# A change to a kernel

A Trainium2 kernel in raw Bass. Each change is traced through the code before it is run; then its result is given, and at the end why.

## The inputs

From the reference program:

~~~python
D_MODEL = 1024
BATCH = 1
SEQ = 512
DEPTH = 2
CHUNK = 64
HEAD_DIM = 64
NORM_EPS = 1e-6
D_FF = 2816
A_HEADS = 4
A_LEFT_CHUNKS = 8
A_REL_PAST = 128
A_REL_SIZE = CHUNK + A_REL_PAST
B_HEADS = 4
B_CONV = 4
C_Q_HEADS = 8
C_KV_HEADS = 2
C_WINDOW = 128
C_WINDOW_CHUNKS = C_WINDOW // CHUNK
ROPE_THETA = 10000.0
N_BRANCH = 3
N_ADA = 9
A_W = A_HEADS * HEAD_DIM
B_W = B_HEADS * HEAD_DIM
C_QW = C_Q_HEADS * HEAD_DIM
C_KVW = C_KV_HEADS * HEAD_DIM
IN_SIZES = (A_W, A_W, A_W, 3 * B_W, B_W, B_HEADS, B_HEADS, C_QW, C_KVW, C_KVW, N_BRANCH * D_MODEL)
IN_TOTAL = 3 * A_W + 4 * B_W + 2 * B_HEADS + C_QW + 2 * C_KVW + N_BRANCH * D_MODEL
F32 = jnp.float32
kernel_name = 'hybrid_chunk_causal_encoder_block'
_drawn_inputs = setup_inputs
def setup_inputs(seed: int = 0) -> dict:
    key = jax.random.key(seed)
    ks = jax.random.split(key, 24)
    def nrm(k, shape, scale):
        return jax.random.normal(k, shape, jnp.float32) * scale
    def gain(k, shape):
        return 1.0 + 0.05 * jax.random.normal(k, shape, jnp.float32)
    dt = jnp.exp(jax.random.uniform(ks[12], (DEPTH, B_HEADS), jnp.float32, math.log(1e-3), math.log(1e-1)))
    return {
        'x': nrm(ks[0], (BATCH, SEQ, D_MODEL), 1.0),
        'c': nrm(ks[1], (BATCH, D_MODEL), 1.0),
        'ada_w': nrm(ks[2], (DEPTH, D_MODEL, N_ADA * D_MODEL), 0.5 * D_MODEL ** -0.5),
        'ada_b': nrm(ks[3], (DEPTH, N_ADA * D_MODEL), 0.1),
        'ffn1_norm_g': gain(ks[4], (DEPTH, D_MODEL)),
        'ffn1_w_in': nrm(ks[5], (DEPTH, D_MODEL, 2 * D_FF), D_MODEL ** -0.5),
        'ffn1_w_out': nrm(ks[6], (DEPTH, D_FF, D_MODEL), D_FF ** -0.5),
        'mix_norm_g': gain(ks[7], (DEPTH, D_MODEL)),
        'mix_w_in': nrm(ks[8], (DEPTH, D_MODEL, IN_TOTAL), D_MODEL ** -0.5),
        'a_rel_bias': nrm(ks[9], (DEPTH, A_HEADS, A_REL_SIZE), 0.5),
        'b_conv_w': nrm(ks[10], (DEPTH, B_CONV, 3 * B_W), B_CONV ** -0.5),
        'b_a_log': jnp.log(jax.random.uniform(ks[11], (DEPTH, B_HEADS), jnp.float32, 1.0, 16.0)),
        'b_dt_bias': dt + jnp.log(-jnp.expm1(-dt)),
        'b_norm_g': gain(ks[13], (DEPTH, HEAD_DIM)),
        'c_sinks': nrm(ks[14], (DEPTH, C_Q_HEADS), 1.0),
        'w_up_a': nrm(ks[15], (DEPTH, A_W, D_MODEL), A_W ** -0.5),
        'w_up_b': nrm(ks[16], (DEPTH, B_W, D_MODEL), B_W ** -0.5),
        'w_up_c': nrm(ks[17], (DEPTH, C_QW, D_MODEL), C_QW ** -0.5),
        'mix_w_out': nrm(ks[18], (DEPTH, D_MODEL, D_MODEL), D_MODEL ** -0.5),
        'ffn2_norm_g': gain(ks[19], (DEPTH, D_MODEL)),
        'ffn2_w_in': nrm(ks[20], (DEPTH, D_MODEL, 2 * D_FF), D_MODEL ** -0.5),
        'ffn2_w_out': nrm(ks[21], (DEPTH, D_FF, D_MODEL), D_FF ** -0.5),
        'final_norm_g': gain(ks[22], (D_MODEL,)),
    }
def setup_inputs(seed=0):
    import zlib
    import numpy as np
    out = dict(_drawn_inputs(seed))
    spreads = {}
    factors = {'ffn1_norm_g': 5.019,
     'mix_norm_g': 3.318,
     'a_rel_bias': 3.478,
     'b_norm_g': 6.765,
     'c_sinks': 46.651,
     'ffn2_norm_g': 5.062}
    for name, (base, spread) in spreads.items():
        noise = np.random.default_rng([zlib.crc32(name.encode()), seed]).standard_normal(out[name].shape)
        drawn = base * np.exp(spread * noise) if base else spread * noise
        out[name] = jnp.asarray(drawn.astype(out[name].dtype))
    for name, factor in factors.items():
        out[name] = (out[name] * factor).astype(out[name].dtype)
    return out
~~~

## The kernel

This version passes the check below. Parts that the changes do not touch are left out, as marked.

~~~python
from contextlib import ExitStack
import numpy as np
import concourse.bass as bass
from concourse import mybir
F32 = mybir.dt.float32
F32R = mybir.dt.float32r
ALU = mybir.AluOpType
ACT = mybir.ActivationFunctionType
AX = mybir.AxisListType
P = 128
D_MODEL, SEQ, DEPTH = 1024, 512, 2
CHUNK, HEAD = 64, 64
# ... lines 13 to 15 left out
TT = SEQ // P
NCH = SEQ // CHUNK
# ... lines 18 to 32 left out
HALVES_IN_TURN = (0, 2, 1, 3)
QUARTERS_IN_TURN = ((0, 0), (1, 1), (0, 1), (1, 0))
ACROSS = ((slice(0, 64), slice(64, 128)), (slice(64, 128), slice(0, 64)))
PAIRS = TT // 2
# ... lines 37 to 46 left out
    def __init__(self, sem, per_layer, credit=0):
        self.sem, self.per_layer, self.credit = sem, per_layer, credit
    def at(self, layer, n):
        return layer * self.per_layer + (n + self.credit)
def encoder_kernel(nc, a, out):
    ctx = ExitStack()
    with ctx:
        base = [16512]
        def place(name, shape, dt, at=None):
# ... lines 56 to 124 left out
        bp = place("bp", [P, 8, SEQ], F32, W0)
        intra = place("intra", [P, TT, 4, CHUNK], F32, W0 + 16384)
# ... lines 127 to 130 left out
        st = place("st", [P, NCH + 1, 2, HEAD], F32, A0 + 12288)
# ... lines 132 to 152 left out
        PS = ctx.enter_context(nc.psum_tensor("PS", [P, 8, SEQ], F32))
        gates_dram = nc.dram_tensor("gates_dram", (24, P, SEQ), F32, kind="Internal").ap()
        def sig(name, per_layer=0, credit=0):
            return Signal(ctx.enter_context(nc.semaphore(name)), per_layer, credit)
# ... lines 157 to 161 left out
        yl_done = sig("yl_done")
        ssq_all = sig("ssq_all")
        row_used = sig("row_used")
        shift_mm = sig("shift_mm")
        shift_done = sig("shift_done")
        scaled_out = sig("scaled_out")
        rstd_kept = sig("rstd_kept")
        consts_in = sig("consts_in")
        tables_in = sig("tables_in")
        cond_in = sig("cond_in")
        cond_done = sig("cond_done")
        layer_in = sig("layer_in", 16 * 5)
        x_in = [sig(f"x_in{j}") for j in range(KD // 2)]
        xn_done = sig("xn_done")
        first_mods = sig("first_mods")
        cond_k_in = sig("cond_k_in")
        mean_in = sig("mean_in")
        ada0_mm = sig("ada0_mm")
        ada0_in = [sig(f"ada0_in{j}") for j in range(ADA_LOTS)]
        ada_in = [sig(f"ada_in{j}") for j in range(2)]
        ada_step = sig("ada_step", ADA_LAYER, ADA_FIRST)
        mod_done = sig("mod_done", 3)
        gate_sum_done = sig("gate_sum_done", 3)
        gate_mods_done = sig("gate_mods_done", 3)
        mods_done = sig("mods_done", 3)
        bias_masked = sig("bias_masked", 1)
        norm_mm = sig("norm_mm", 3)
        rstd_mm = sig("rstd_mm", 3)
        root_done = sig("root_done", 3)
        rstd_done = sig("rstd_done", 3)
        t_done = sig("t_done", 24)
        uh_done = sig("uh_done", 24)
        ul_done = sig("ul_done", 24)
        silu_done = sig("silu_done", 44, 2)
        h_done = sig("h_done", 44, 2)
        hh_done = sig("hh_done", 44)
        hl_done = sig("hl_done", 44)
        x_done = sig("x_done", 40, 2)
        sq_done = sig("sq_done", 24)
        ssq_done = sig("ssq_done", 18)
        in_done = sig("in_done", 44, 4)
        ab_mm = sig("ab_mm", 1)
        ab_copied = sig("ab_copied", 1)
        ab_tr = sig("ab_tr", 1)
        gate_out = [sig(f"gate_out{j}", 16 * 12) for j in range(2)]
        gate_back = [sig(f"gate_back{j}", 16 * 3 * 4) for j in range(2)]
        conv_done = sig("conv_done", 6)
        conv_silu = sig("conv_silu", 6)
        conv_step = sig("conv_step", 18)
        l2_sq = sig("l2_sq", 4)
        l2_mm = sig("l2_mm", 4)
        l2_root = sig("l2_root", 4)
        l2_inv = sig("l2_inv", 4)
        qk_done = sig("qk_done", 4)
        ab_v = sig("ab_v", 7)
        ab_a = sig("ab_a", 7)
        gc_mm = sig("gc_mm", 1)
        gcb_mm = sig("gcb_mm", 2)
        eg_mm = sig("eg_mm", 2)
        bb_mm = sig("bb_mm", 2)
        kk_mm = sig("kk_mm", 2)
        tr_mm = sig("tr_mm", 4)
        diff_done = sig("diff_done", 2)
        decay_done = sig("decay_done", 2)
        eg_done = sig("eg_done", 2)
        mask_step = sig("mask_step", 4)
        lt_done = sig("lt_done", 2)
        tok_done = sig("tok_done", 4)
        qe_done = sig("qe_done", 2)
        ct_done = sig("ct_done", 12)
        u_done = sig("u_done", 12)
        tm_done = sig("tm_done", 10)
        y_mm = sig("y_mm", 12)
        y_done = sig("y_done", 10)
        z_mm = sig("z_mm", 10)
        uw_mm = sig("uw_mm", 2)
        uw_done = sig("uw_done", 2)
        settled = sig("settled")
        st_zero = sig("st_zero", 1)
        ws_mm = sig("ws_mm", 8)
# ... lines 242 to 248 stand in the diff
        on_mm = sig("on_mm", 2)
        on_root = sig("on_root", 2)
        on_step = sig("on_step", 6)
        ob_hi = sig("ob_hi", 2)
        ob_lo = sig("ob_lo", 2)
        rot_in = [sig("rot_in0", 16 * 4 * 3), sig("rot_in1", 16 * 4 * 2)]
        rot_step = sig("rot_step", 10)
        rope_done = sig("rope_done", 5)
        vt_mm = sig("vt_mm", 2)
        vt_done = sig("vt_done", 2)
        s_mm = sig("s_mm", 8)
        s_step = sig("s_step", 28)
        bias_done = sig("bias_done", 5)
        negmax_done = sig("negmax_done", 8)
        exp_done = sig("exp_done", 8)
        prob_done = sig("prob_done", 8)
        pt_mm = sig("pt_mm", 14)
        pt_done = sig("pt_done", 14)
        pv_mm = sig("pv_mm", 8)
        o_hi = sig("o_hi", 8)
        o_lo = sig("o_lo", 8)
        sig_done = sig("sig_done", 8)
        merge_step = sig("merge_step", 16)
        up_part = sig("up_part", 16)
        mg_part = sig("mg_part", 8)
        mg_used = sig("mg_used", 8, 2)
        mh_done = sig("mh_done", 8)
        ml_done = sig("ml_done", 8)
        out_ready = sig("out_ready")
        out_done = [sig(f"out_done{j}") for j in range(2)]
        block = ctx.enter_context(nc.Block())
        def half_columns(m, lv, which):
            return m[:, :, :].rearrange("p s (b two w) -> p (s b) two w", two=2, w=2 ** lv)[:, :, which, :]
        def half_bank(bank, lv):
            return PS[:, bank, 0:8 * HALF].rearrange("p (b w) -> p b w", w=2 ** lv)
        def norm_index(l, s):
            return 3 * l + s - 1
        def scaled_rows(s):
            return (hh, hl) if s == 2 else (uh, ul)
        def out_index(l, sub, half, d):
            return (0, 16, 24)[sub] + (8 * half if sub != 1 else 0) + d
        @block.sync
        def _(e):
            e.dma_start(ones_mean[:, :], a["ones_mean"]).then_inc(mean_in.sem, 16)
            e.dma_start(cond_k[:, :], a["c_k"]).then_inc(cond_k_in.sem, 16)
            for j in range(KD // 2):
                e.dma_start(x[:, 2 * j:2 * j + 2, :], a["x"][:, 2 * j:2 * j + 2, :]).then_inc(x_in[j].sem, 16)
            e.dma_start(ident_q[:, :], a["ident_q"]).then_inc(consts_in.sem, 16)
            for t, src in ((eps, "eps"), (ident, "ident"), (ada_b, "ada_b"), (final_g, "final_g")):
                e.dma_start(t[:, :], a[src]).then_inc(consts_in.sem, 16)
            e.dma_start(norm_g[:, :, :], a["norm_g"]).then_inc(consts_in.sem, 16)
            def ada_lot(lot):
                e.dma_start(ada0[:, lot, :, :, :], a["ada_first"][lot]).then_inc(ada0_in[lot].sem, 16)
            def load(l, m, j, src, K, norms=0):
                if norms and j < 2:
                    e.wait_ge(shift_mm.sem, norms)
                n = l * UNITS + (4 * m + j + 1)
                e.wait_ge(hi_ready.sem, n)
                e.wait_ge(lo_ready.sem, n)
                e.dma_start(raw[:, j, 0:K * P], src).then_inc(arrived[j].sem, 16)
            for l in range(DEPTH):
                def ffn(first, name):
                    m0 = first // RAW
                    for half, F in enumerate(F_HALF):
                        start = l == 0 and first == 0 and half == 0
                        if start:
                            for j in range(4):
                                if j < 2:
                                    ada_lot(j)
                                elif j == 2:
                                    for lot in range(2, ADA_LOTS):
                                        if lot == 4:
                                            e.dma_start(cond[:, :], a["c"].broadcast_to([P, KD * P]))\
                                                .then_inc(cond_in.sem, 16)
                                        ada_lot(lot)
                                load(0, 0, j, a[name + "_in"][j], KD)
                        elif half == 0:
                            for j in range(4):
                                load(l, m0, j, a[name + "_in"][l * 44 + j], KD)
                        norms = 0 if half or start else norm_index(l, first // SUB) + 1
# ... lines 329 to 392 left out
        def _(e):
# ... lines 394 to 524 left out
            def mixing(l):
# ... lines 526 to 554 left out
                for i, v in enumerate((uh, ul, uh, ul)):
                    for g in range(4):
                        k = g + 4 * (i // 2)
                        mm = e.matmul(PS[32 * g:32 * g + 32, 6, :], ab_w[:, k, :], v[:, k, :].bitcast(F32),
                                      start=i == 0, stop=i == 3, skip_group_check=True)
# ... lines 560 to 584 left out
                halves = (slice(0, 64), slice(64, 128))
                def run_decay(q):
                    if q:
                        e.wait_ge(tok_done.sem, tok_done.at(l, 2 * q))
                    for r in halves:
                        e.matmul(PS[r, 4 if q else 5, :], later_c[r, :],
                                 ident_c[r, :].unsqueeze(1).broadcast_to([64, 8, CHUNK]), start=True, stop=False,
                                 skip_group_check=True)
                    for ts in range(8):
                        t, s = 2 * q + ts // 4, ts % 4
                        for r in halves:
                            mm = e.matmul(PS[r, 4 if q else 5, ts * CHUNK:(ts + 1) * CHUNK],
                                          sc[r, 4 * t + s:4 * t + s + 1].broadcast_to([64, CHUNK]), tri_c[r, :],
                                          start=False, stop=True, skip_group_check=True)
                    mm.then_inc(gcb_mm.sem, 1)
                def decay_by_column(q):
                    if q:
                        e.wait_ge(diff_done.sem, diff_done.at(l, q + 1))
                    for tp in range(2):
                        for s in HALVES_IN_TURN:
                            par, pair = s // 2, s % 2
                            g = 4 * (2 * q + tp) + s
                            mm = e.matmul(PS[halves[par], 4 if q else 7, (2 * tp + pair) * P:(2 * tp + pair + 1) * P],
                                          sc[:, g:g + 1].broadcast_to([P, 64]), tri[:, :], start=True, stop=True)
                    mm.then_inc(eg_mm.sem, 1)
                def beta_and_products(q):
                    if q:
                        e.wait_ge(eg_done.sem, eg_done.at(l, q + 1))
                    for ts in range(8):
                        g = 16 + 4 * (2 * q + ts // 4) + ts % 4
                        for r in halves:
                            mm = e.matmul(PS[r, 4 if q else 6, ts * CHUNK:(ts + 1) * CHUNK],
                                          sc[r, g:g + 1].broadcast_to([64, CHUNK]), ident_c[r, :], start=True, stop=True)
                    mm.then_inc(bb_mm.sem, 1)
                    for x2 in range(2):
                        for tp in range(2):
                            for pair in range(2):
                                for par, c in QUARTERS_IN_TURN:
                                    r = halves[par]
                                    c0 = (2 * q + tp) * P + c * CHUNK
                                    o0 = (4 * x2 + 2 * tp + pair) * CHUNK
                                    mm = e.matmul(PS[halves[c], 2 + par, o0:o0 + CHUNK], bp[r, 2 + pair, c0:c0 + CHUNK],
                                                  bp[r, (2 if x2 == 0 else 0) + pair, c0:c0 + CHUNK],
                                                  start=True, stop=True)
                    mm.then_inc(kk_mm.sem, 1)
                def by_token(t):
                    if t % 2:
                        e.wait_ge(tok_done.sem, tok_done.at(l, t))
                    elif t:
                        e.wait_ge(lt_done.sem, lt_done.at(l, t // 2 + 1))
                    for y in range(4):
                        mm = e.transpose(PS[:, 4, y * P:(y + 1) * P], bp[:, 2 + y, t * P:(t + 1) * P], ident[:, :])
                    mm.then_inc(tr_mm.sem, 1)
                def squares(bank, lhs, rhs):
                    for ts in range(8):
                        for h in range(2):
                            r, o = halves[h], halves[h if rhs is None else 1 - h]
                            mm = e.matmul(PS[o, bank, ts * CHUNK:(ts + 1) * CHUNK], lhs[r, ts, :],
                                          ident_c[r, :] if rhs is None else rhs[r, ts, :], start=True, stop=True)
                    return mm
                def half_square(bank, lhs, rhs, lv, which, ts, h, across):
                    r, o = halves[h], halves[1 - h if across else h]
                    v = rhs[r, ts, :].rearrange("p (b two w) -> p b two w", two=2, w=2 ** lv)[:, :, which, :]
                    return e.matmul(PS[o, bank, ts * HALF:(ts + 1) * HALF].rearrange("p (b w) -> p b w", w=2 ** lv),
                                    lhs[r, ts, :], v, start=True, stop=True)
                def left_products(lv):
                    for ts in range(8):
                        for h in range(2):
                            mm = half_square(5, cT, Tm, lv, 0, ts, h, True)
                    return mm
                def updates(lv):
                    for ts in range(8):
                        for h in range(2):
                            mm = half_square(6, Ym[lv], Um, lv, 1, ts, h, False)
                        if lv < LEVELS - 1:
                            for h in range(2):
                                mm = half_square(7, Um, Ym[lv], lv, 0, ts, h, True)
                    return mm
                run_decay(0)
                beta_and_products(0)
                decay_by_column(0)
                by_token(0)
                gates(4)
                for q in range(PAIRS):
                    if q:
                        gates(2)
                    for lv in range(LEVELS):
                        g = LEVELS * q + lv
                        e.wait_ge(ct_done.sem, ct_done.at(l, g + 1))
                        if lv == 0:
                            if q:
                                e.wait_ge(uw_done.sem, uw_done.at(l, q))
                            else:
                                e.wait_ge(eg_done.sem, eg_done.at(l, 1))
                            squares(7, cT, None).then_inc(y_mm.sem, 1)
                        else:
                            e.wait_ge(tm_done.sem, tm_done.at(l, 5 * q + lv))
                            left_products(lv).then_inc(y_mm.sem, 1)
                        if q + 1 < PAIRS:
                            if lv == 2:
                                run_decay(q + 1)
                            if lv == 3:
                                decay_by_column(q + 1)
                            if lv == 4:
                                beta_and_products(q + 1)
                        if lv == 0 and q:
                            by_token(2 * q)
                        gates(GATES_Y[g])
                        if lv > 0:
                            e.wait_ge(y_done.sem, y_done.at(l, 5 * q + lv))
                            e.wait_ge(u_done.sem, u_done.at(l, g))
                            updates(lv).then_inc(z_mm.sem, 1)
                        gates(2)
                        if lv == 0:
                            by_token(2 * q + 1)
                    e.wait_ge(u_done.sem, u_done.at(l, LEVELS * (q + 1)))
                    e.wait_ge(tok_done.sem, tok_done.at(l, 2 * (q + 1)))
                    vb = v_beta[:, :, :, :].rearrange("p t s n -> p (t s) n")
                    kb = k_beta[:, :, :, :].rearrange("p t s n -> p (t s) n")
                    squares(5, Um, vb)
                    for tp in range(2):
                        for pair in range(2):
                            for c, par in QUARTERS_IN_TURN:
                                r, ts = halves[1 - c], 4 * tp + 2 * par + pair
                                mm = e.matmul(PS[halves[par], 6 + c, (2 * tp + pair) * CHUNK:(2 * tp + pair + 1) * CHUNK],
                                              kb[r, ts, :], Um[r, ts, :], start=True, stop=True)
                    mm.then_inc(uw_mm.sem, 1)
                gates(2)
# ... lines 713 to 718 stand in the diff
                        e.wait_ge(st_done.sem, st_done.at(l, n))
                    settle()
                    for s in HALVES_IN_TURN:
                        par, pair = s // 2, s % 2
                        r = slice(64 * par, 64 * par + 64)
# ... lines 724 to 729 stand in the diff
                    for s in HALVES_IN_TURN:
                        par, pair = s // 2, s % 2
                        mm = e.matmul(PS[64 * par:64 * par + 64, 4 + n % 2, pair * HEAD:(pair + 1) * HEAD],
# ... lines 733 to 757 stand in the diff
                        for h in (0, 4, 1, 5, 2, 6, 3, 7):
                            r = halves[h // 4]
                            mm = e.matmul(PS[:, h // 4, (h % 4) * P:(h % 4 + 1) * P], ct[h % 4][r, 0:P], ct[4][r, 0:P],
                                          start=True, stop=True)
                    else:
                        for j in range(4):
                            for kv, c in QUARTERS_IN_TURN:
                                q0 = t * P + c * CHUNK
                                mm = e.matmul(PS[halves[c], 2 * (t % 2) + kv, j * P:(j + 1) * P],
                                              ct[j][halves[kv], q0:q0 + CHUNK], ct[4][halves[kv], q0 - CHUNK:q0 + CHUNK],
                                              start=True, stop=True)
                    mm.then_inc(s_mm.sem, 1)
                def outputs_c(t):
                    if t == 0:
                        for kv in range(2):
                            mm = e.matmul(PS[halves[kv], 6, :], v_win[:, 0, 64 * kv:64 * kv + 64], pT[:, 2 * PT_AT[0] + kv, :],
                                          start=True, stop=True)
                    else:
                        for c in range(2):
                            v = v_win[:, t, :] if c else v_off[:, t - 1, :]
                            q0 = c * CHUNK
                            for kv in range(2):
                                mm = e.matmul(
                                    PS[halves[kv], 6, :].rearrange("p (a n) -> p a n", a=4)[:, :, q0:q0 + CHUNK],
                                    v[:, 64 * kv:64 * kv + 64],
                                    pT[:, 2 * PT_AT[t] + kv, :].rearrange("p (a n) -> p a n", a=4)[:, :, q0:q0 + CHUNK],
                                    start=True, stop=True)
                    mm.then_inc(pv_mm.sem, 1)
                gates(4)
                e.wait_ge(st_done.sem, st_done.at(l, NCH))
                for i in range(2):
                    e.wait_ge(on_sq.sem, on_sq.at(l, i + 1))
                    e.matmul(PS[:, 4 + i, :], same_chunk[:, :], sq[:, i, :], start=True, stop=True)\
                        .then_inc(on_mm.sem, 1)
                for t in range(TT):
                    mm = e.transpose(PS[:, 6, t * P:(t + 1) * P], ct[5][:, t * P:(t + 1) * P], ident[:, :])
                for t in range(TT - 1):
                    t0 = t * P + CHUNK
                    mm = e.transpose(PS[:, 3, t * P:(t + 1) * P], ct[5][:, t0:t0 + P], ident[:, :])
                mm.then_inc(vt_mm.sem, 1)
                e.wait_ge(in_done.sem, in_done.at(l, M_A))
                scores_c(0)
                proj_a(0)
                for t in range(TT):
                    if t == TT - 1:
                        gates(6)
                    else:
                        if t:
                            proj_a(2 * t)
                        if t == 0:
                            e.wait_ge(vt_done.sem, vt_done.at(l, 1))
                        elif t == 1:
                            e.wait_ge(bias_done.sem, bias_done.at(l, 1))
                        else:
                            e.wait_ge(exp_done.sem, exp_done.at(l, t))
                        scores_c(t + 1)
                        proj_a(2 * t + 1, range(0, 4 if t else 6))
                    if t == 0:
                        e.wait_ge(on_root.sem, on_root.at(l, 2))
                    else:
                        e.wait_ge(pt_done.sem, pt_done.at(l, t))
                    e.wait_ge(prob_done.sem, prob_done.at(l, t + 1))
                    for h in range(8):
                        mm = e.transpose(PS[:, 4 + h // 4, (h % 4) * P:(h % 4 + 1) * P],
                                         sco[:, h, (t % 2) * P:(t % 2 + 1) * P], ident[:, :])
                    mm.then_inc(pt_mm.sem, 1)
                    if t == TT - 1:
                        gates(2)
                    else:
                        proj_a(2 * t + 1, range(4 if t else 6, 8))
                    e.wait_ge(pt_done.sem, pt_done.at(l, t + 1))
                    if t >= 1:
                        e.wait_ge(o_lo.sem, o_lo.at(l, t))
                    outputs_c(t)
                def scores_a(t):
                    for h in range(4):
                        r = slice(64 * (h % 2), 64 * (h % 2) + 64)
                        mm = e.matmul(PS[:, h, 0:(t + 1) * P], pc[r, h // 2, t * P:(t + 1) * P],
                                      pc[r, 2 + h // 2, 0:(t + 1) * P], start=True, stop=True)
                    mm.then_inc(s_mm.sem, 1)
# ... lines 838 to 901 left out
        def steps(e, l, first, count, K, nxt, split, use, to_norm=False, deferred=None):
# ... lines 903 to 930 left out
        def _(e):
# ... lines 932 to 1001 left out
            def mixing(l):
# ... lines 1003 to 1044 left out
                for m in range(14):
                    if m == 13:
                        ab_nonlinear()
                    project(m, bp[:, m, :] if m < M_C else ct[m - M_C][:, :], m % 4)
                    if 2 <= m <= 7:
                        e.wait_ge(conv_done.sem, conv_done.at(l, m - 1))
                        e.activation(bp[:, m - 2, :], t_buf[:, m % 2, :], ACT.Silu).then_inc(conv_silu.sem, 1)
                    if 8 <= m <= 11:
# ... lines 1053 to 1056 left out
                        e.activation(sq[:, i % 2, :], bp[:, i, :], ACT.Square).then_inc(l2_sq.sem, 1)
# ... lines 1058 to 1067 left out
                def decays(q):
                    e.wait_ge(diff_done.sem, diff_done.at(l, q + 1))
                    if q:
                        e.wait_ge(lt_done.sem, lt_done.at(l, q))
                        e.wait_ge(qe_done.sem, qe_done.at(l, q))
# ... lines 1073 to 1077 left out
                for q in range(PAIRS):
                    for lv in range(LEVELS):
# ... lines 1080 to 1086 left out
                        if lv == 3 and q + 1 < PAIRS:
# ... lines 1088 to 1098 left out
                for c in range(2):
                    by_chunk = bp[:, 4:6, :].rearrange("p a n -> p (a n)").rearrange("p (u c n) -> p c u n", c=2, n=CHUNK)
# ... lines 1101 to 1103 left out
                for i in range(2):
                    e.activation(sq[:, i, :], bp[:, 4 + i, :], ACT.Square).then_inc(on_sq.sem, 1)
# ... lines 1106 to 1114 left out
                def normalised_hi(i):
                    e.wait_ge(on_step.sem, on_step.at(l, 3 * (i + 1)))
                    e.activation(oh[:, 2 + i, :], bp[:, 4 + i, :], ACT.Copy).then_inc(ob_hi.sem, 1)
# ... lines 1118 to 1245 left out
        def _(e):
# ... lines 1247 to 1308 left out
            def ada_unit(l, pair, j, u):
                e.wait_ge(ada_in[j].sem, l * (16 * ADA_LAYER // 2) + 16 * pair + 16)
                STT(out=ada_raw[:, j, :], in0=ada_raw[:, j, :], scalar=1.0, in1=cond[:, :], op0=ALU.mult, op1=ALU.mult,
                    accum_out=ada_sum[:, bass.ds(u, 1)]).then_inc(ada_step.sem, 1)
            def ada_main(l, pair, j):
                ada_unit(l, pair, j, l * ADA_LAYER + 2 * pair + (ADA_FIRST + j))
            def ada_next(l, pair, j):
                ada_unit(l, pair, j, l * -ADA_LAYER + 2 * pair + (ADA_LAYER - ADA_MAIN + j))
# ... lines 1317 to 1378 left out
            def mixing(l):
# ... lines 1380 to 1392 left out
                times_root(l, MIX, (0, 1), (bp[:, 0, :], bp[:, 1, :]))
                for m in range(14):
                    if m >= 10:
# ... lines 1396 to 1399 left out
                        STT(out=bp[:, i, :], in0=bp[:, i, :], scalar=HEAD ** -0.5 if i < 2 else 1.0,
# ... lines 1401 to 1411 left out
                    if m < 6:
# ... lines 1413 to 1415 left out
                        y, v = t_buf[:, m % 2, :], bp[:, m, :]
# ... lines 1417 to 1452 left out
                def products(q, x2, dst):
                    for par in range(2):
                        last = TTo(dst[:, :, 2 * par:2 * par + 2, :],
                                   PS[:, 2 + par, 256 * x2:256 * x2 + 256].rearrange("p (t a n) -> p t a n", t=2, a=2),
                                   tiles(dcy)[:, :, 2 * par:2 * par + 2, :], ALU.mult)
                    last.then_inc(mask_step.sem, 1)
                def within(q):
                    e.wait_ge(decay_done.sem, decay_done.at(l, q + 1))
                    e.wait_ge(kk_mm.sem, kk_mm.at(l, q + 1))
                    products(q, 1, intra[:, 2 * q:2 * q + 2, :, :])
# ... lines 1463 to 1467 left out
                def decayed_q(q):
# ... lines 1469 to 1471 left out
                    v = bp[:, 0:2, 2 * P * q:2 * P * (q + 1)].rearrange("p a (t n) -> p t a n", t=2)
                    TTo(v, v, eg[:, :, :, :], ALU.mult).then_inc(qe_done.sem, 1)
# ... lines 1474 to 1492 left out
                for q in range(PAIRS):
# ... lines 1494 to 1509 left out
                    for lv in range(LEVELS):
# ... lines 1511 to 1518 left out
                        if lv == LEVELS - 1 and q + 1 < PAIRS:
# ... lines 1520 to 1532 left out
                        if q + 1 < PAIRS:
# ... lines 1534 to 1539 left out
                e.memset(st[:, 0, :, :], 0.0).then_inc(st_zero.sem, 1)
                e.wait_ge(uw_done.sem, uw_done.at(l, PAIRS))
                e.wait_ge(qe_done.sem, qe_done.at(l, PAIRS))
                e.wait_ge(st_zero.sem, st_zero.at(l, 1))
                for n in range(NCH):
                    t, pb = n // 2, 64 * (n % 2)
                    e.wait_ge(ws_mm.sem, ws_mm.at(l, n + 1))
                    for par in range(2):
                        v = u_val[pb:pb + 64, t, 2 * par:2 * par + 2, :]
                        last = TTo(v, v, PS[pb:pb + 64, 2 + par, 0:2 * HEAD].rearrange("p (a n) -> p a n", a=2),
                                   ALU.subtract)
                    last.then_inc(vnew_done.sem, 1)
                    e.wait_ge(kv_mm.sem, kv_mm.at(l, n + 1))
                    if n >= 1:
                        e.wait_ge(st_done.sem, st_done.at(l, n))
                    for pair in range(2):
                        last = STT(out=st[:, n + 1, pair, :], in0=st[:, n, pair, :], scalar=egl[:, t, pair, n % 2:n % 2 + 1],
                                   in1=PS[:, 4 + n % 2, pair * HEAD:(pair + 1) * HEAD], op0=ALU.mult, op1=ALU.add)
# ... lines 1558 to 1562 left out
                def normalised(i):
# ... lines 1564 to 1566 left out
                    STT(out=bp[:, 4 + i, :], in0=bp[:, 4 + i, :], scalar=small[:, 8:9], in1=h32[:, i, :],
# ... lines 1568 to 1570 left out
                    TTo(bp[:, 4 + i, :], bp[:, 4 + i, :], bp[:, 6 + i, :], ALU.mult).then_inc(on_step.sem, 1)
                def normalised_lo(i):
                    e.wait_ge(ob_hi.sem, ob_hi.at(l, i + 1))
                    TTo(ol[:, 2 + i, :], bp[:, 4 + i, :], oh[:, 2 + i, :], ALU.subtract).then_inc(ob_lo.sem, 1)
# ... lines 1575 to 1800 left out
    same = q // CHUNK == c // CHUNK
# ... lines 1802 to 1832 left out
~~~

## The check

Each version is built for the chip and then run in the instruction-level simulator with its race detector on. The run must end, and the outputs must be finite and agree with the reference within bounds. A version can fail by a data race, a semaphore race, a deadlock, NaN or inf, wrong values, a read of memory that it has not written, or a refusal by the build. The simulator fills memory that was never written with NaN and refuses most reads of bytes that still belong to an earlier tile.

## Change 1, to the kernel above

~~~diff
--- before.py
+++ after.py
@@ -242,7 +242,6 @@
         vnew_done = sig("vnew_done", 8)
         kv_mm = sig("kv_mm", 8)
         st_done = sig("st_done", 8)
-        intra_mm = sig("intra_mm", 1)
         o_mm = sig("o_mm", 1)
         o_done = sig("o_done", 1)
         on_sq = sig("on_sq", 2)
@@ -713,6 +712,7 @@
                 e.wait_ge(st_zero.sem, st_zero.at(l, 1))
                 e.wait_ge(rope_done.sem, rope_done.at(l, 5))
                 e.wait_ge(uw_done.sem, uw_done.at(l, PAIRS))
+                e.wait_ge(qe_done.sem, qe_done.at(l, PAIRS))
                 for n in range(NCH):
                     t, pb = n // 2, 64 * (n % 2)
                     if n >= 1:
@@ -724,6 +724,13 @@
                         mm = e.matmul(PS[pb:pb + 64, 2 + par, pair * HEAD:(pair + 1) * HEAD],
                                       wT[r, pair, n * CHUNK:(n + 1) * CHUNK], st[r, n, pair, :], start=True, stop=True)
                     mm.then_inc(ws_mm.sem, 1)
+                    for s in HALVES_IN_TURN:
+                        par, pair = s // 2, s % 2
+                        r = halves[par]
+                        o0 = (TT * pair + n // 2) * CHUNK
+                        e.matmul(PS[r, 6 + n % 2, o0:o0 + CHUNK], st[r, n, pair, :],
+                                 bp[r, pair, n * CHUNK:(n + 1) * CHUNK], start=n < 2 and pair == 0, stop=False,
+                                 skip_group_check=True)
                     gates(1)
                     e.wait_ge(vnew_done.sem, vnew_done.at(l, n + 1))
                     settle()
@@ -733,25 +740,13 @@
                                       k_dec[pb:pb + 64, t, s, :], u_val[pb:pb + 64, t, s, :], start=True, stop=True)
                     mm.then_inc(kv_mm.sem, 1)
                     gates(1)
-                e.wait_ge(qe_done.sem, qe_done.at(l, PAIRS))
                 for t in range(TT):
                     for pair in range(2):
                         o0 = (TT * pair + t) * CHUNK
                         for c, par in QUARTERS_IN_TURN:
                             ts = 2 * par + pair
                             mm = e.matmul(PS[halves[par], 6 + c, o0:o0 + CHUNK], u_val[halves[c], t, ts, :],
-                                          intra[halves[c], t, ts, :], start=t == 0 and pair == 0, stop=True,
-                                     skip_group_check=True)
-                mm.then_inc(intra_mm.sem, 1)
-                e.wait_ge(intra_mm.sem, intra_mm.at(l, 1))
-                for n in range(NCH):
-                    for s in HALVES_IN_TURN:
-                        par, pair = s // 2, s % 2
-                        r = halves[par]
-                        o0 = (TT * pair + n // 2) * CHUNK
-                        mm = e.matmul(PS[r, 6 + n % 2, o0:o0 + CHUNK], st[r, n, pair, :],
-                                      bp[r, pair, n * CHUNK:(n + 1) * CHUNK], start=False, stop=True,
-                                      skip_group_check=True)
+                                          intra[halves[c], t, ts, :], start=False, stop=True, skip_group_check=True)
                 mm.then_inc(o_mm.sem, 1)
                 def scores_c(t):
                     if t == 0:
~~~

### Trace

1. Hunks in order.
 - Declarations: the semaphore `intra_mm` goes.
 - Before the state loop, the tensor queue gains `e.wait_ge(qe_done.sem, qe_done.at(l, PAIRS))`.
 - In the loop, after `ws_mm`, four matmuls per n take `st[r, n, pair, :]` and `bp[r, pair, ...]` into bank `6 + n % 2`, columns `o0:o0+64`, with `start=n < 2 and pair == 0` and no increment.
 - After the loop, the old `qe_done` wait goes. The `intra` products change from `start=t == 0 and pair == 0` to `start=False`. The `intra_mm` increment and wait and the whole state-times-query loop are removed. `o_mm` now sits on the last `intra` matmul.

2. Do the new and old products name the same elements? For n, the new o0 is (4*pair + n//2)*64 in bank 6 + n%2, partitions `halves[par]`. The `intra` side uses (4*pair + t)*64, bank 6 + c, `halves[par]`. With t = n//2 and c = n%2 these coincide: n=5, pair=1 gives bank 7, columns 384:448, and t=2, c=1, pair=1 gives the same. The last, n=7 and pair=1, ends at column 512, the edge of the bank. The expressions for `st` and `bp` are unchanged from the removed loop, so shapes are 64x64 in fp32.

3. Accumulate bits. `HALVES_IN_TURN` is 0, 2, 1, 3, so (par, pair) runs (0,0), (1,0), (0,1), (1,1). At n=0 the first two start in bank 6, on partitions 0-63 and then 64-127. Per the Trainium skill (PSUM page), a starting matmul clears the bits of its whole 2 KiB bank on the quadrants it writes, so these two clear bank 6 entirely, each in its own two quadrants.
 The pair 1 matmuls follow at column 256 with clear bits and overwrite. n=1 does the same in bank 7. At n=2, o0 is 64 and 320, start is false, and the bits are still clear, so it overwrites. n=4 and n=6 take columns 128/384 and 192/448.
 Can a later start erase a finished piece? Starts occur only at n=0 and n=1, each before any other piece of its bank and half. By n=7 every column of both banks has its bit set, and each `intra` matmul adds exactly once. The sum is the old one with its terms exchanged.

4. Who else holds banks 6 and 7 when n=0 writes them, far earlier than before? The previous writer is the last pair's w products, `PS[halves[par], 6 + c, ...]`, ending in `uw_mm`. The loop is preceded by `e.wait_ge(uw_done.sem, uw_done.at(l, PAIRS))`. The copying code is not printed, but the first ws matmul reads `wT`, the product of those banks, under that same wait. The triangular code also reuses bank 7 in `squares(7, cT, None)` after `uw_done.at(l, q)`. So the wait stands for evacuation of these banks.
 Inside the loop, printed accesses use banks 2 and 3 (ws, the vector subtract) and 4 and 5 (kv, the vector update). None use 6 or 7. `gates(1)` is not printed. Gates already run between `updates`, which write 6 and 7, and `gates(4)` runs after `o_mm` while 6 and 7 hold unread output, which shows them keeping off these banks in the neighbouring phases.

5. Reads of `st`. At n=0 the queue has waited `st_zero`; at n>=1 it waits `st_done.at(l, n)`, which covers the vector write of `st[:, n, ...]`. While slot n is read, the vector engine writes slot n+1. Slots do not overlap, so no write-after-read arises within the loop. The next reuser has `o_mm`, whose matmul is later in queue order than every `st` read; the skill's TensorE page gives matmuls program-order completion, so the increment covers the unmarked ones.

6. Reads of `bp[:, 0:2]`. The vector engine scales them in place with `TTo(v, v, eg...)` and increments `qe_done`, once per pair. The moved wait asks for both before the first read.
 Could the earlier wait lock up? The vector queue itself waits `qe_done.at(l, PAIRS)` before its own n loop, so both increments come from work before any `vnew_done`. The tensor queue needed `vnew_done.at(l, 1)` inside n=0 already. Thus the old program also required the scaling to finish before n=0 could end, and the moved wait adds no cycle.

7. Reads of `intra` and `u_val` after the loop. `u_val` is final at `vnew_done.at(l, 8)`, waited at n=7. `intra` is written by `within` on the vector engine, announced through `mask_step`. The printed placement of the calls is missing, but the vector instructions before `vnew_done` include the `qe_done` wait that the old code leaned on, and the tensor queue now has both waits ahead of these reads. Nothing is lost.

8. What else did the removed `intra_mm` wait do? It separated two kinds of matmul accumulating into the same bank and half from different row tiles. `intra` in bank 6+c uses rows `halves[c]`; the state product uses rows `halves[par]`. In bank 7, partitions 0-63, the state product has rows 0-63 and `intra` rows 64-127. The skill's PSUM page says two tensor-engine writes from different row tiles into one bank and quadrant collide if simultaneous. So is there still an ordering in the reversed sequence?
 The last state product is at n=7. After it the queue runs `gates(1)`, `e.wait_ge(vnew_done.sem, vnew_done.at(l, 8))`, `settle()`, four kv matmuls, `gates(1)`, then `intra`. `vnew_done` follows `ws_mm`, incremented one step before the state product, so that wait alone does not cover it. `settle()` does come after it. Its body is left out; a signal `settled` of its own and its place before each row-tiled group point to a completion wait on the queue, which would cover n=7.
 For n=6 into bank 6, still more waits intervene. This is a place where an unseen line carries weight.

9. Row tiles within the new group: rows `halves[par]` write partitions `halves[par]`, so the two tiles meet one bank only in different quadrants. Across n with the same parity the row tile for a given half does not change.

10. Names and engines. `halves` is in scope, `mm` still holds the ws and kv instructions where increments are attached, and no printed line still uses `intra_mm`. The operands are SBUF to PSUM on the tensor engine. `o_mm` still counts one per layer.

11. Weighing. Addresses, bits, waits and counts all come out. The riskiest new access is the `intra` write into bank 7 over the n=7 state product from the other row tile; the `settle()` between them appears to close it. If it does not, the fault would be a PSUM race. The forecast is that the version passes.

Verdict before the run: it passes the check (chance of passing: 77 in 100).

### Result

The version failed with a data race.

~~~text
PsumBankConflict: PSUM bank conflict (core 0): PE WRITE(PS) and the earlier PE WRITE(PS) both use PSUM bank 7, partitions 0-31, and nothing orders them: the earlier instruction is PE instruction #3457 and engine PE is only synchronized with PE instructions through #3454. PSUM collision: two Tensor Engine matmuls from different row tiles (stationary operands at SBUF partitions 0 and 64, tiling mode 64x64) write the same PSUM bank quadrant (partitions 0-63 and 0-63) without ordering. The PE array runs different row tiles of one tiling mode concurrently; on trn2 this is NRT error 1004 (PSUM_COLLISION) at 4 or more fp32 columns per matmul and silently wrong sums at 1-2 columns.
Prior Instruction I-4506 :  PE Matmult out=[dt.float32@PS_set+4032:[[4096, 64], [1, 64]]] in=[dt.float32@bp_106_set+960:[[4096, 64], [1, 64]], dt.float32@st_112_set+960:[[1152, 64], [1, 64]]] start_tensor_calc=False stop_tensor_calc=False tile_size=(64, 64) tile_position=(0, 0) 
Current Instruction I-4529 :  PE Matmult out=[dt.float32@PS_set+3584:[[4096, 64], [1, 64]]] in=[dt.float32@intra_107_set+65536:[[1024, 64], [1, 64]], dt.float32@u_val_109_set+65536:[[1024, 64], [1, 64]]] start_tensor_calc=False stop_tensor_calc=True tile_size=(64, 64) tile_position=(64, 0) 
~~~

## Trying a fix

Step 8 raised this pair and let `settle()` close it; the message shows it did not. The earlier write I-4506 is PE #3457: PS offset 4032 is bank 7, column 448, and bp and st offset 960 give n=7, pair=1, row tile 0. The current I-4529 is the first `intra` product with c=1: offset 3584, bank 7, column 0, u_val at partition 64. Both write partitions 0-63. The known order ends at #3454, likely the last ws matmul, reached through `vnew_done`; state products follow it. Replacing `intra_mm` and its wait with queue order set this off. A repair must wait for completion of the last state products before `intra`. `kv_mm` of n=7 is incremented by a later matmul on the same queue, so waiting for it needs no new semaphore.

~~~diff
--- before.py
+++ after.py
@@ -741,4 +741,5 @@
                     mm.then_inc(kv_mm.sem, 1)
                     gates(1)
+                e.wait_ge(kv_mm.sem, kv_mm.at(l, NCH))
                 for t in range(TT):
                     for pair in range(2):
~~~

Matmuls complete in program order, so `kv_mm` at 8 per layer covers all state products before any `intra` write. The count is reached by instructions already queued, so no deadlock arises, and the next layer's increments come after the wait. Accumulate bits and addresses are unchanged. The remaining risk is a second conflict behind the first, in left-out readers or `gates`; banks 6 and 7 are otherwise quiet in printed lines, so a pass is likely. Chance of passing: 91 in 100.

The patched version passed the check.

The run confirms that a wait on the n=7 `kv_mm` increment closes the race; the patched version was not run on a chip. The patch cures the fault and keeps the new order of the products. One detail before the patch was wrong: I-4529 is not the first `intra` product with c=1. `QUARTERS_IN_TURN` gives c=1, par=1 first, which writes partitions 64-127 from the same row tile as the state products there. I-4529 is the second, with c=1 and par=0, and the first to write partitions 0-63 of bank 7. That #3454 is the last ws matmul remains a guess, marked "likely".

## Why change 1 failed

The rule is on the Trainium skill's PSUM page: matmuls from different row tiles of one tiling mode may not write one bank and quadrant unordered. Before the change, the removed `intra_mm` wait kept the two groups apart. By the TensorE page matmuls complete in program order, so an increment on a later matmul covers the state products.

The hazard is the chip's own, by the PSUM page: error 1004 when such writes overlap. Whether these two would overlap in time was not run.

The trace in hindsight. Step 8 reached the exact bank, partitions, row tiles and removed wait, and rightly said that `vnew_done` "alone does not cover it". It then closed the question on a guess: "a signal `settled` of its own and its place before each row-tiled group point to a completion wait". The run denies that ordering.

The printed code spoke against the guess. The old code put an explicit `e.wait_ge(intra_mm.sem, intra_mm.at(l, 1))` at this very boundary. In the failing version no printed wait on the tensor queue between the n=7 state products and the `intra` products names an increment that is ordered after those state products. Nor does `settle()` stand "before each row-tiled group": in the printed lines it precedes only the ws and the kv matmuls, not the state products or the `intra` products. Step 11 repeated the guess as "appears to close it".

Step 8's reason for bank 6 was vague: the n=6 products precede the n=7 ws matmuls, so `vnew_done.at(l, 8)` covers them, and only bank 7 is exposed. Step 4 also claimed too much in saying that the place of `gates(4)` "shows" the gates keeping off banks 6 and 7.

To carry over. When matmuls from two row tiles of one tiling mode write one PSUM bank and quadrant, accumulating or not, find between them an explicit drain, or a wait on an increment carried by the last earlier-tile matmul that writes there, by a matmul after it, or by an instruction that follows, on its own engine, a wait for such an increment. A helper's name, or a wait on an increment that is not ordered after those matmuls, does not order them.
